# A change to a kernel

A Trainium2 kernel in raw Bass. Each change is traced through the code before it is run; then its result is given, and at the end why.

## The inputs

From the reference program:

~~~python
D_MODEL = 1024
BATCH = 1
SEQ = 256
DEPTH = 1
N_DIFF_HEADS = 4
DIFF_HEAD_DIM = 64
DIFF_V_DIM = 2 * DIFF_HEAD_DIM
DIFF_WIDTH = N_DIFF_HEADS * DIFF_V_DIM
N_MLSTM_HEADS = 4
MLSTM_QK_DIM = 64
MLSTM_V_DIM = 128
MLSTM_WIDTH = N_MLSTM_HEADS * MLSTM_V_DIM
MIX_WIDTH = DIFF_WIDTH + MLSTM_WIDTH
CONV_WIDTH = 4
CHUNK = 64
Q_BLOCK = 128
D_FF = 4 * D_MODEL
ROPE_THETA = 10000.0
EPS = 1e-6
IN_SIZES = (
    N_DIFF_HEADS * 2 * DIFF_HEAD_DIM,
    N_DIFF_HEADS * 2 * DIFF_HEAD_DIM,
    DIFF_WIDTH,
    N_MLSTM_HEADS * MLSTM_QK_DIM,
    N_MLSTM_HEADS * MLSTM_QK_DIM,
    MLSTM_WIDTH,
    MLSTM_WIDTH,
    N_MLSTM_HEADS,
    N_MLSTM_HEADS,
)
IN_WIDTH = sum(IN_SIZES)
IN_OFFSETS = tuple(int(o) for o in np.cumsum(IN_SIZES)[:-1])
CONV_CH = 2 * N_MLSTM_HEADS * MLSTM_QK_DIM
DEPTH_2 = 2
N_HEADS = 16
HEAD_DIM = D_MODEL // N_HEADS
ROPE_DIM = HEAD_DIM // 4
ROPE_THETA_2 = 500000.0
ATTN_SCALE = HEAD_DIM ** -0.5
N_DIL = len(DILATED_PAIRS)
BAND_BLOCK = 128
def setup_inputs(seed=0):
    out = dict(first_inputs(seed))
    for name, value in second_inputs(seed + 1).items():
        if name != "x":
            out[name + "_2"] = value
    return out
def setup_inputs(seed=0):
    import zlib
    import numpy as np
    out = dict(_drawn_inputs(seed))
    spreads = {}
    factors = {'conv_b': 5.146,
     'b_igate': 8.0,
     'lambda_q2': 5.863,
     'lambda_k2': 8.0,
     'a_q_norm_2': 5.524,
     'a_k_norm_2': 6.022,
     'b_q_norm_2': 7.272,
     'b_k_norm_2': 7.165,
     'ffn_conv_b_2': 8.0,
     'lambda_q1': 8.0,
     'lambda_k1': 8.0}
    for name, (base, spread) in spreads.items():
        noise = np.random.default_rng([zlib.crc32(name.encode()), seed]).standard_normal(out[name].shape)
        drawn = base * np.exp(spread * noise) if base else spread * noise
        out[name] = __import__('jax').numpy.asarray(drawn.astype(out[name].dtype))
    for name, factor in factors.items():
        out[name] = (out[name] * factor).astype(out[name].dtype)
    return out
~~~

## The kernel

This version passes the check below. Parts that the changes do not touch are left out, as marked.

~~~python
from contextlib import ExitStack, contextmanager
import numpy as np
import concourse.bass as bass
import concourse.mybir as mybir
F32 = mybir.dt.float32
F32R = mybir.dt.float32r
ALU = mybir.AluOpType
ACT = mybir.ActivationFunctionType
AX = mybir.AxisListType
P = 128
S = 256
TOK = S // P
D = 1024
KT = D // P
HD = 64
# ... lines 16 to 26 left out
NG = 3
ROT = 16
# ... lines 29 to 80 left out
class Stage:
    def __init__(self, name, trips=1, uses=(), quarters=(), counts=None):
        self.name, self.trips, self.uses, self.quarters = name, trips, list(uses), list(quarters)
        self.counts = dict(counts or {})
        assert trips == 1 or len(self.quarters) % SLOTS == 0
class Plan:
# ... lines 87 to 114 left out
    def filled(self, s, name, i=0):
        bank, n = s.use[name]
        return self.at(s, ("bank", bank), n + 1, i)
    def free(self, s, name, i=0):
        bank, n = s.use[name]
        return self.at(s, ("bank", bank), n, i)
    def slot(self, s, n):
        return (s.q0 + n) % SLOTS
    def turn(self, s, n, i=0, ahead=0):
        v = (s.q0 + n + ahead) // SLOTS
# ... lines 125 to 132 stand in the diff
def row_out_quarters():
    return [None] * 3 + ["r2"] + [None] * 3 + ["r3"]
def row_out_uses():
    return [("r0", 0), ("r2", 2), ("r1", 1), ("r3", 3)]
# ... lines 137 to 139 left out
        out += [(f"s{u}", u % 2), (f"p{u}", 2 + u % 2), (f"o{u}", 4 + u % 2)]
    return out
# ... lines 142 to 150 stand in the diff
        counts={"gates": 5, "lnf": 2, "gate_w": 2, "rot": 4, "cv": 4, "ecv": 1, "mqk": 2, "sig": 1, "dve_step": 16})
    diff_s = Stage("diff", uses=attention_uses(8),
# ... lines 153 to 156 left out
    mls = Stage("mlstm", uses=mls_uses, counts={"wm": 4, "oms": 4, "dve_step": 17, "act_step": 1, "orstd": 1, "osq": 1})
    proj_a = []
    q_a = []
    for g in range(NG):
# ... lines 161 to 163 left out
    half_a = Stage("half_a", trips=2, uses=proj_a + attention_uses(16), quarters=q_a,
# ... lines 165 to 171 left out
    def ffn(tag):
        up = {"cv": 4, "silu": 1, "u": 1, "uhi": 1, "ulo": 1, "dve_step": 4}
        return [
            Stage(f"ffn_{tag}_head", uses=up_names("a") + up_names("b"),
                  quarters=[None] * 3 + ["a3"] + [None] * 3 + ["b3"] + [None] * 2,
                  counts={k: 2 * v for k, v in up.items()}),
            Stage(f"ffn_{tag}_loop", trips=(U2 - 3) // 2, uses=up_names("a") + up_names("b"),
                  quarters=[None] * 3 + ["a3"] + [None] * 5 + ["b3"] + [None] * 2,
                  counts={k: 2 * v for k, v in up.items()}),
            Stage(f"ffn_{tag}_tail", uses=up_names("a") + acc,
                  quarters=[None] * 3 + ["a3"] + [None] * 3 + ["acc3"], counts=up),
        ]
    mlp_up = {"u": 1, "uhi": 1, "ulo": 1}
    stages = [
        Stage("load", counts={"dve_step": 5}),
        norm_stage("norm_in1"), in1, diff_s, mls,
# ... lines 188 to 194 stand in the diff
        Stage("mlp_tail", uses=acc, quarters=[None] * 3 + ["acc3"]),
        Stage("post_mlp", counts={"msq": 4, "pms": 1, "rstd": 1, "act_step": 1, "x_new": 2}),
# ... lines 197 to 207 stand in the diff
    return ap.rearrange("p (h s d) -> p h s d", h=heads, s=halves, d=dim)
def blocks_kernel(nc, ins, out, at_const, at_col, at_row):
    plan = make_plan()
    st = plan.stage
    at, filled, free = plan.at, plan.filled, plan.free
    with ExitStack() as ctx:
# ... lines 214 to 217 left out
        ps = ctx.enter_context(nc.psum_tensor("ps", [P, 8, 512], F32))
# ... lines 219 to 224 left out
        aT_hi = sb("aT_hi", [P, KT, S], F32R)
        aT_lo = sb("aT_lo", [P, KT, S], F32R)
# ... lines 227 to 249 left out
        atok = sb("atok", [P, 2, TOK, 4])
# ... lines 251 to 273 left out
        full = [sem(f"full{b}") for b in range(8)]
        drained = [sem(f"drained{b}") for b in range(8)]
# ... lines 276 to 284 left out
        def is_full(stg, name, i=0):
            return full[stg.use[name][0]], filled(stg, name, i)
        def is_drained(stg, name, i=0):
            return drained[stg.use[name][0]], filled(stg, name, i)
        def is_free(stg, name, i=0):
            return drained[stg.use[name][0]], free(stg, name, i)
        def bank(stg, name):
            return stg.use[name][0]
# ... lines 293 to 299 left out
        def after_sum(name, last):
            return [is_drained(st[name], last[t]) for t in range(TOK)]
# ... lines 302 to 322 left out
        def _(sp):
# ... lines 324 to 329 left out
            def load_cols(stg, i, n0, w, c0):
                for q in range(4):
                    sl = slice(c0, c0 + 512) if isinstance(c0, int) else bass.ds(c0, 512)
                    slot = plan.slot(stg, n0 + q)
                    if stg.q0 + n0 + q >= SLOTS:
                        sp.wait_ge(lo_done[slot], plan.turn(stg, n0 + q, i))
# ... lines 336 to 339 left out
            def load_rows(stg, i, n0, nq, w, t0):
                for q in range(nq):
                    slot = plan.slot(stg, n0 + q)
                    if stg.q0 + n0 + q >= SLOTS:
                        sp.wait_ge(lo_done[slot], plan.turn(stg, n0 + q, i))
                    r0 = (t0 + q) * P
# ... lines 346 to 394 left out
            for b, (t, h) in enumerate(((0, 0), (0, 1), (1, 0), (1, 1))):
                sp.wait_ge(*is_drained(st["ffn_b_tail"], f"acc{2 * t + h}"))
# ... lines 397 to 436 left out
        def _(pe):
# ... lines 438 to 440 left out
                return slot
            def signal(stg, n, ins_):
# ... lines 443 to 453 stand in the diff
                            if k == 0:
                                pe.wait_ge(*is_free(stg, names[t], i))
                            ah, al = (a[:, k, t * P:(t + 1) * P] for a in (aT_hi, aT_lo))
                            pe.matmul(o, ah, wh, start=(k == 0), stop=False)
                            pe.matmul(o, ah, wl, start=False, stop=False)
                            last = pe.matmul(o, al, wh, start=False, stop=(k == KT - 1))
                            if k == KT - 1:
# ... lines 461 to 471 stand in the diff
                            o = ps[:, bank(stg, names[f]), 0:S]
                            if k == 0:
                                pe.wait_ge(*is_free(stg, names[f], i))
                            pe.matmul(o, wh, aT_hi[:, k, :], start=(k == 0), stop=False)
                            pe.matmul(o, wh, aT_lo[:, k, :], start=False, stop=False)
                            last = pe.matmul(o, wl, aT_hi[:, k, :], start=False, stop=(k == KT - 1))
                            if k == KT - 1:
                                last.then_inc(full[bank(stg, names[f])], 1)
                    if q < 3:
                        signal(stg, n0 + q, last)
            def down(stg, i, n0, tiles, first=False, final=False):
                for f in tiles:
                    slot = await_weights(stg, n0 + f, i)
                    for t in range(TOK):
                        ah, al = (u[:, f * S + t * P:f * S + (t + 1) * P] for u in (u_hi, u_lo))
                        for h in range(2):
# ... lines 488 to 494 left out
                            if e0:
                                last.then_inc(full[2 * t + h], 1)
                    if not e0:
                        signal(stg, n0 + f, last)
            def turn(stg, src, order):
# ... lines 500 to 507 stand in the diff
                            m = const("perm_in")
                            o = o.rearrange("p (r t c) -> p r t c", t=TOK, c=8)[:, :, t, :]
                        else:
# ... lines 511 to 517 stand in the diff
            def attention(stg, units, i, probs, ready=None, prefix=""):
                units = list(units)
                n = len(units)
                for u in range(n + 2):
                    if u < n:
                        un = units[u]
                        b = bank(stg, f"s{u}")
# ... lines 525 to 527 left out
                        last.then_inc(full[b], 1)
                    if 1 <= u <= n:
                        v = u - 1
                        b = bank(stg, f"p{v}")
# ... lines 532 to 535 left out
                        last.then_inc(full[b], 1)
                    if u >= 2:
# ... lines 538 to 540 left out
                        pe.wait_ge(*is_drained(stg, f"p{v}", i))
# ... lines 542 to 545 left out
                        last.then_inc(full[b], 1)
            def turn_heads(stg, names, i, n_rot):
                pe.wait_ge(s["rot"], at(stg, "rot", n_rot, i))
                for h in range(2):
                    b = bank(stg, names[h])
# ... lines 551 to 554 left out
                                                xq[:, t, (2 * h + j) * P:(2 * h + j + 1) * P], ident)
                    last.then_inc(full[b], 1)
# ... lines 557 to 564 stand in the diff
                for k in range(KT):
                    o = ps[:, 7, t * 8:(t + 1) * 8]
                    ah, al = (a[:, k, t * P:(t + 1) * P] for a in (aT_hi, aT_lo))
                    gh, gl = (g_[:, k * 8:(k + 1) * 8] for g_ in (gt_hi, gt_lo))
                    pe.matmul(o, ah, gh, start=(k == 0), stop=False)
# ... lines 570 to 592 stand in the diff
            dense_rows(S_, 0, 20, ("mo0", "mo1"))
            S_ = st["diff"]
            for nm in ("qt0", "qt1", "kt0", "kt1", "dv0", "dv1"):
                pe.wait_ge(*is_drained(st["in1"], nm))
# ... lines 597 to 600 left out
            for nm in ("mv0", "mv1"):
                pe.wait_ge(*is_drained(st["in1"], nm))
            sel = const("sel", "p (h c) -> p h c", dict(h=NH1))
            for h in range(NH1 + 1):
                if h < NH1:
                    pe.wait_ge(*is_free(S_, f"m{h}"))
                    pe.matmul(ps[:, 6, 0:S], sel[0:4, h, :], gm[0:4, 6, :], start=True, stop=True).then_inc(full[6], 1)
                    r0 = (h % 2) * HD
                    pe.wait_ge(*is_free(S_, f"s{h}"))
                    kk, qq = mqkT[r0:r0 + HD, 2 + h // 2, :], mqkT[r0:r0 + HD, h // 2, :]
                    pe.matmul(ps[:, 7, 0:S], kk[:, 0:P], qq, start=True, stop=True)
                    pe.matmul(ps[:, 7, S:S + P], kk[:, P:S], qq[:, P:S], start=True, stop=True).then_inc(full[7], 1)
                if h >= 1:
                    g = h - 1
                    b = bank(S_, f"o{g}")
                    pe.wait_ge(*is_free(S_, f"o{g}"))
                    pe.wait_ge(*is_drained(S_, f"s{g}"))
                    pe.matmul(ps[:, b, 0:129], pts[:, g % 2, 0:P], vm(0)[:, g, 0:129], start=True, stop=True)
                    pe.matmul(ps[:, b, 256:385], pts[:, g % 2, P:2 * P], vm(0)[:, g, 0:129], start=True, stop=False)
                    pe.matmul(ps[:, b, 256:385], pts[:, g % 2, 2 * P:3 * P], vm(1)[:, g, 0:129],
                              start=False, stop=True).then_inc(full[b], 1)
            pe.wait_ge(s["osq"], at(st["mlstm"], "osq", 1))
# ... lines 623 to 641 stand in the diff
            S_ = st["mlp_loop"]
            with trips(pe, S_) as i:
                dense_cols(S_, i, 0, A4)
                await_hidden(S_, 0, i)
                down(S_, i, 4, range(4))
# ... lines 647 to 656 stand in the diff
                    turn_heads(S_, (f"kt{g}0", f"kt{g}1"), i, 4 * g + 4)
                g = groups - 1
                for nm in (f"v{g}0", f"v{g}1", f"kt{g}0", f"kt{g}1"):
# ... lines 660 to 669 stand in the diff
                S_ = st[f"ffn_{tag}_loop"]
                with trips(pe, S_) as i:
                    dense_cols(S_, i, 0, A4)
                    await_hidden(S_, 0, i)
                    down(S_, i, 4, range(2))
                    dense_cols(S_, i, 6, B4)
                    await_hidden(S_, 1, i)
                    down(S_, i, 10, range(2))
                S_ = st[f"ffn_{tag}_tail"]
                dense_cols(S_, 0, 0, A4)
                await_hidden(S_, 0, 0)
                down(S_, 0, 4, range(2))
# ... lines 682 to 692 stand in the diff
            turn(st["turn_a"], o_sb, "out")
# ... lines 694 to 704 stand in the diff
            turn(st["turn_b"], o_sb, None)
            project_out("out_b", "turn_b")
            ffn("b")
        @block.scalar
        def _(act):
            chain = Chain(act, "act_step")
            LN_EXP = "natural_log_exp_and_others"
            def split(stg, n, i=0):
# ... lines 713 to 717 left out
                act.activation(w_hi[:, slot, :], w_in[:, slot, :], ACT.Copy).then_inc(hi_done[slot], 1)
            def splits(stg, ns, i=0):
                for n in ns:
                    split(stg, n, i)
            def rsqrt(dst, src, tmp, key):
                chain.link(act.activation(tmp, src, ACT.Ln, bias=EPS))
                act.activation(dst, tmp, ACT.Exp, scale=-0.5).then_inc(s[key], 1)
            def turned(stg, gain):
# ... lines 726 to 732 stand in the diff
                act.activation(hid[:].rearrange("p a b -> p (a b)"), x[:, 0, :], ACT.Square, scale=D ** -0.5,
                               accum_out=stat("ms", 2)[:, 0:1]).then_inc(s["ms"], 1)
# ... lines 735 to 738 left out
                act.activation(xn[:, 1, :], x[:, 1, :], ACT.Copy, scale=stat("rstd", 2)[:, 1:2]).then_inc(s["xn"], 1)
                chain.leave()
                turned(stg, gain)
            def post_norm(name, out_stage, names):
                stg = st[name]
                chain.enter(stg, 0)
                for n, nm in enumerate(names):
                    act.wait_ge(*is_full(out_stage, nm))
# ... lines 747 to 753 left out
            def attention(stg, units, i, outs_raw=False):
                units = list(units)
                n = len(units)
                for u in range(n + 1 + (outs_raw and 1)):
                    if u < n:
                        un = units[u]
                        act.wait_ge(*is_drained(stg, f"s{u}", i))
                        if u >= 2 and not outs_raw:
                            act.wait_ge(*is_full(stg, f"p{u - 2}", i))
# ... lines 763 to 770 left out
                    if 1 <= u <= n:
                        v = u - 1
                        act.wait_ge(*is_full(stg, f"p{v}", i))
                        if v >= 2:
                            act.wait_ge(*is_full(stg, f"o{v - 2}", i))
                        W = units[v]["tiles"] * P
                        b = bank(stg, f"p{v}")
                        act.activation(pts[:, v % 2, 0:W], ps[:, b, 0:W], ACT.Copy).then_inc(drained[b], 1)
                    if outs_raw and u >= 2:
# ... lines 780 to 782 left out
                        act.wait_ge(*is_full(stg, f"o{v}", i))
                        o = o_sb[:, un["tok"], un["head"] * P:(un["head"] + 1) * P]
                        act.activation(o, ps[:, b, 0:P], ACT.Copy).then_inc(drained[b], 1)
            def evac_v(stg, name, i, dst, src=None):
                act.wait_ge(*is_full(stg, name, i))
                b = bank(stg, name)
                src = ps[:, b, :] if src is None else src
                act.activation(dst, src, ACT.Copy).then_inc(drained[b], 1)
            def evac_q(stg, name, i, j0, scale):
                act.wait_ge(*is_full(stg, name, i))
# ... lines 793 to 798 left out
                last.then_inc(drained[b], 1)
            def evac_k(stg, name, i, j0, scale):
                act.wait_ge(*is_full(stg, name, i))
                b = bank(stg, name)
                act.activation(kT[:, j0:j0 + 2, :], ps[:, b, :].rearrange("p (j s) -> p j s", j=2), ACT.Copy,
                               scale=scale).then_inc(drained[b], 1)
            act.preload_act_table_set(LN_EXP)
            S_ = st["norm_in1"]
            act.wait_ge(s["const_in"], 48)
            norm(S_, col("g_mix"), [(s["x_in"], 16)] * TOK)
            for slot in range(SLOTS):
                act.wait_ge(loaded[slot], 16)
                act.activation(w_hi[:, slot, :], w_in[:, slot, :], ACT.Copy).then_inc(hi_done[slot], 1)
                if slot == 0:
                    act.wait_ge(s["gate_in"], 16)
                    act.activation(gt_hi[:], gt_in[:], ACT.Copy).then_inc(s["gate_w"], 1)
            act.wait_ge(s["lam"], 1)
            act.activation(stat("elam", 2), stat("dots", 2), ACT.Exp).then_inc(s["lam"], 1)
# ... lines 817 to 831 stand in the diff
                act.activation(hid[:, f, :], ps[:, 4 + f, 0:S], ACT.Identity, scale=col("cw1", f * 4 + 3),
                               bias=col("cb1", f)).then_inc(s["cv"], 1)
# ... lines 834 to 839 stand in the diff
            act.wait_ge(s["const_ready"], 2)
            for j in range(2):
# ... lines 842 to 848 left out
            for t in range(TOK):
                act.wait_ge(*is_full(S_, f"mo{t}"))
                act.activation(sqb[:, t, :], ps[:, 4 + t, :], ACT.Exp, scale=-1.0).then_inc(drained[4 + t], 1)
# ... lines 852 to 858 left out
            act.wait_ge(*is_drained(st["in1"], "gate_m"))
            for h in range(NH1):
                act.wait_ge(*is_drained(S_, f"m{h}"))
# ... lines 862 to 872 left out
            def relu_rows(stg, i, names, first):
                for f in range(4):
                    act.wait_ge(*is_full(stg, names[f], i))
                    act.activation(hid[:, f, :], ps[:, 4 + f, 0:S], ACT.Relu).then_inc(drained[4 + f], 1)
            def hidden_hi(stg, i, n, W=4 * S):
                act.wait_ge(s["u"], at(stg, "u", n, i))
                act.activation(u_hi[:, 0:W], u32[:, 0:W], ACT.Copy).then_inc(s["uhi"], 1)
            A4, B4 = [f"a{f}" for f in range(4)], [f"b{f}" for f in range(4)]
# ... lines 881 to 896 left out
            def project_heads(S_, i, groups, layer):
                n = [0]
                def head_norms(names):
                    for t in range(TOK):
                        act.wait_ge(*is_full(S_, names[t], i))
                        if n[0] >= 2:
                            act.wait_ge(s["ms8"], at(S_, "ms8", n[0] - 1, i))
                        act.activation(sqb[:, t, :], ps[:, bank(S_, names[t]), :], ACT.Square,
                                       scale=HD ** -0.5).then_inc(s["sq"], 1)
                        n[0] += 1
                        act.wait_ge(s["ms8"], at(S_, "ms8", n[0], i))
                        rsqrt(stat(f"rs8{t}", 8), stat(f"ms8{t}", 8), stat(f"ln8{t}", 8), "rs8")
                for g in range(groups):
                    q0 = g * 12
                    splits(S_, range(q0, q0 + 4), i)
                    head_norms((f"q{g}0", f"q{g}1"))
                    splits(S_, range(q0 + 4, q0 + 8), i)
                    for j in range(2):
                        evac_q(S_, f"qt{g}{j}", i, g * 4 + 2 * j, gq[:, 2 * (layer * 3 + g):2 * (layer * 3 + g) + 1])
                    head_norms((f"k{g}0", f"k{g}1"))
                    splits(S_, range(q0 + 8, q0 + 12), i)
                    for t in range(TOK):
                        evac_v(S_, f"v{g}{t}", i, vv[:, t, g * 512:(g + 1) * 512])
                    for j in range(2):
                        evac_k(S_, f"kt{g}{j}", i, g * 4 + 2 * j, gq[:, 2 * (layer * 3 + g) + 1:2 * (layer * 3 + g) + 2])
            def ffn(tag, layer):
                W = 2 * S
                cw = col(f"cw2{tag}").rearrange("p (j c) -> p j c", c=16)
                def convolve(stg, i, names, j, n):
                    for f in range(4):
                        act.wait_ge(*is_full(stg, names[f], i))
                        sc = cw[:, bass.ds(j, 1), 4 * f + 2:4 * f + 3].rearrange("p a b -> p (a b)")
                        bi = cw[:, bass.ds(j, 1), 4 * f + 3:4 * f + 4].rearrange("p a b -> p (a b)")
                        act.activation(hid[:, f, :], ps[:, 4 + f, 0:S], ACT.Identity, scale=sc, bias=bi).then_inc(s["cv"], 1)
                    for f in range(2):
                        act.wait_ge(*is_drained(stg, names[f], i))
# ... lines 933 to 990 left out
        def _(dve):
            chain = Chain(dve, "dve_step")
            link = chain.link
            def split(stg, n, i=0):
# ... lines 995 to 998 left out
                dve.tensor_tensor(w_lo[:, slot, :], w_in[:, slot, :], w_hi[:, slot, :].bitcast(F32),
                                  ALU.subtract).then_inc(lo_done[slot], 1)
            def splits(stg, ns, i=0):
                for n in ns:
                    split(stg, n, i)
            def turned(stg, gain):
# ... lines 1005 to 1013 stand in the diff
                                         op0=ALU.mult, op1=ALU.add,
# ... lines 1015 to 1018 left out
                turned(stg, gain)
            def post_norm(name, gain):
# ... lines 1021 to 1026 left out
                for b in range(4):
                    t, h = divmod(b, 2)
                    sl = slice(h * 512, (h + 1) * 512)
                    dve.scalar_tensor_tensor(out=xn[:, t, sl], in0=ps[:, b, :], scalar=stat("prstd", 2)[:, t:t + 1],
                                             in1=row(gain)[:, sl], op0=ALU.mult, op1=ALU.mult).then_inc(drained[b], 1)
                for t in range(TOK):
                    for h in range(2):
                        b = 2 * t + h
                        sl = slice(h * 512, (h + 1) * 512)
                        if h == 0:
                            dve.wait_ge(drained[b + 1], at(stg, ("bank", b + 1), 0))
# ... lines 1038 to 1040 left out
            def add_rows(stg, names):
                for b in range(4):
                    t, h = divmod(b, 2)
                    dve.wait_ge(*is_full(stg, names[b]))
                    sl = slice(h * 512, (h + 1) * 512)
                    dve.tensor_tensor(x[:, t, sl], ps[:, b, :], x[:, t, sl], ALU.add).then_inc(drained[b], 1)
            def attention(stg, units, i, lag_out=2):
# ... lines 1048 to 1050 left out
                for u in range(n + 2):
                    if u < n:
                        un = units[u]
                        dve.wait_ge(*is_full(stg, f"s{u}", i))
# ... lines 1055 to 1062 left out
                        last.then_inc(drained[b], 1)
                    if 1 <= u <= n:
# ... lines 1065 to 1067 left out
                        if v >= 2 and not diff:
                            dve.wait_ge(*is_drained(stg, f"o{v - 2}", i))
                        link(dve.reciprocal(stat(f"rden{v % 2}", 2)[:, 0:nseg], stat(f"den{v % 2}", 2)[:, 0:nseg]))
                        if diff:
# ... lines 1072 to 1074 left out
                            if v >= 2:
                                dve.wait_ge(*is_full(stg, f"p{v - 2}", i))
# ... lines 1077 to 1081 left out
                    if u >= 2 and not diff:
                        v = u - 2
                        un = units[v]
                        dve.wait_ge(*is_full(stg, f"o{v}", i))
# ... lines 1086 to 1091 left out
                        last.then_inc(drained[b], 1)
# ... lines 1093 to 1096 left out
            def sum_square(stg, units, v):
                un = units[v]
                dve.wait_ge(*is_drained(stg, f"o{v}"))
# ... lines 1100 to 1112 left out
            dve.tensor_tensor(gt_lo[:], gt_in[:], gt_hi[:].bitcast(F32), ALU.subtract).then_inc(s["gate_w"], 1)
            for slot in range(SLOTS):
                dve.wait_ge(hi_done[slot], 1)
                dve.tensor_tensor(w_lo[:, slot, :], w_in[:, slot, :], w_hi[:, slot, :].bitcast(F32),
                                  ALU.subtract).then_inc(lo_done[slot], 1)
            lam = row("lambda").rearrange("p (v d) -> p v d", v=4)
            for j in range(2):
                last = dve.tensor_tensor_reduce(out=rt[:, j, 0:HD], in0=lam[:, 2 * j, :], in1=lam[:, 2 * j + 1, :],
                                                scale=1.0, scalar=0.0, op0=ALU.mult, op1=ALU.add,
# ... lines 1122 to 1146 left out
            def rotate_full(names, t):
                dve.wait_ge(*is_full(S_, names[t]))
                b = bank(S_, names[t])
                v = rope_view(ps[:, b, :], 8, 2, 32)
                a = rope_view(xq[:, t, :], 8, 2, 32)
                w = rope_view(sqb[:, t, :], 8, 2, 32)
                rp = const("rope1", "p (c t d) -> p c t d", dict(c=2, t=TOK))
                cos, sin = (rp[:, c, t, :].unsqueeze(1) for c in range(2))
                dve.tensor_tensor(xq[:, t, :].rearrange("p (h d) -> p h d", d=32),
                                  ps[:, b, :].rearrange("p (h d) -> p h d", d=32),
                                  cos.broadcast_to([P, 16, 32]), ALU.mult)
                dve.tensor_tensor(w[:, :, 0, :], v[:, :, 1, :], sin.broadcast_to([P, 8, 32]), ALU.mult)
                dve.tensor_tensor(w[:, :, 1, :], v[:, :, 0, :], sin.broadcast_to([P, 8, 32]), ALU.mult)\
                    .then_inc(drained[b], 1)
                dve.wait_ge(drained[b], filled(S_, names[t]))
# ... lines 1162 to 1171 stand in the diff
                .then_inc(drained[7], 1)
            dve.wait_ge(*is_drained(S_, "gate_t"))
# ... lines 1174 to 1180 stand in the diff
                .then_inc(s["gates"], 1)
            dve.wait_ge(s["gates"], at(S_, "gates", 3))
            link(dve.tensor_tensor(gm[0:4, 5, :], gi[:], gm[0:4, 4, :], ALU.subtract))
            dve.tensor_tensor_scan(gm[0:4, 6, :], gm[0:4, 5, :], gm[0:4, 5, :], 0.0, ALU.max, ALU.bypass)\
# ... lines 1185 to 1191 stand in the diff
                    ins_ = dve.scalar_tensor_tensor(out=hid[:, f, back:S], in0=ps[:, 4 + f, 0:S - back],
                                                    scalar=col("cw1", f * 4 + 3 - back), in1=hid[:, f, back:S],
# ... lines 1194 to 1196 left out
                    else:
                        ins_.then_inc(drained[4 + f], 1)
            dve.wait_ge(drained[7], filled(S_, "mqk3"))
            splits(S_, range(12, 16))
            dve.wait_ge(*is_full(S_, "qt0"))
            dve.wait_ge(*is_full(S_, "qt1"))
            for t in range(TOK):
                rotate_full(("dk0", "dk1"), t)
# ... lines 1205 to 1213 left out
            for t in range(TOK):
                dve.wait_ge(*is_drained(S_, f"mo{t}"))
# ... lines 1216 to 1226 left out
            def mlstm_head(g):
                b = bank(S_, f"o{g}")
                dve.wait_ge(*is_full(S_, f"o{g}"))
# ... lines 1230 to 1240 left out
                last.then_inc(drained[b], 1)
                dve.wait_ge(*is_drained(S_, f"o{g}"))
# ... lines 1243 to 1248 left out
            for h in range(NH1):
                dve.wait_ge(*is_full(S_, f"m{h}"))
                dve.tensor_tensor(sm[:, h % 2, 0:S], ps[:, 6, 0:S], ct, ALU.add)
                dve.tensor_tensor(sm[:, h % 2, S:S + P], ps[:, 6, P:S], ct[:, 0:P], ALU.add).then_inc(drained[6], 1)
                if h >= 1:
                    mlstm_head(h - 1)
                dve.wait_ge(*is_full(S_, f"s{h}"))
                dve.wait_ge(s["wm"], at(S_, "wm", h + 1))
                dve.tensor_tensor(pts[:, h % 2, 0:S + P], ps[:, 7, 0:S + P], prob[:, h % 2, 0:S + P], ALU.mult)\
                    .then_inc(drained[7], 1)
# ... lines 1259 to 1273 left out
            def square(stg, i, n, before):
                for f in range(4):
                    dve.wait_ge(*is_drained(stg, before[f], i))
# ... lines 1277 to 1285 left out
            A4, B4 = [f"a{f}" for f in range(4)], [f"b{f}" for f in range(4)]
# ... lines 1287 to 1302 left out
            def project_heads(S_, i, groups, layer):
                n = [0]
                def head_norms(names, which, j):
                    for t in range(TOK):
                        dve.wait_ge(s["sq"], at(S_, "sq", n[0] + 1, i))
                        dve.tensor_reduce(stat(f"ms8{t}", 8), sqb[:, t, :].rearrange("p (h d) -> p h d", d=HD),
                                          AX.X, ALU.add).then_inc(s["ms8"], 1)
                        n[0] += 1
                        dve.wait_ge(s["rs8"], at(S_, "rs8", n[0], i))
                        b = bank(S_, names[t])
                        xv = xq[:, t, :].rearrange("p (h d) -> p h d", d=HD)
                        dve.tensor_tensor(xv, ps[:, b, :].rearrange("p (h d) -> p h d", d=HD),
                                          stat(f"rs8{t}", 8).unsqueeze(2).broadcast_to([P, 8, HD]),
                                          ALU.mult).then_inc(drained[b], 1)
                        dve.wait_ge(*is_drained(S_, names[t], i))
                        T = tabs[:, j, t, :, :]
                        r1, r2 = (rt[:, c, :].rearrange("p (h d) -> p h d", d=ROT) for c in range(2))
                        dve.tensor_tensor(r1, xv[:, :, 0:ROT], T[:, 0, :].unsqueeze(1).broadcast_to([P, 8, ROT]), ALU.mult)
                        link(dve.tensor_tensor(r2, xv[:, :, 0:ROT], T[:, 1, :].unsqueeze(1).broadcast_to([P, 8, ROT]), ALU.mult))
                        dve.tensor_tensor(xv[:, :, 0:8], r1[:, :, 0:8], r2[:, :, 8:16], ALU.add)
                        dve.tensor_tensor(xv[:, :, 8:16], r1[:, :, 8:16], r2[:, :, 0:8], ALU.add)\
                            .then_inc(s["rot"], 1)
                for g in range(groups):
                    q0 = g * 12
                    splits(S_, range(q0, q0 + 4), i)
                    if g > 0:
                        for j in range(2):
                            dve.wait_ge(*is_full(S_, f"kt{g - 1}{j}", i))
                    head_norms((f"q{g}0", f"q{g}1"), 0, (layer * 3 + g) * 2)
                    splits(S_, range(q0 + 4, q0 + 8), i)
                    for j in range(2):
                        dve.wait_ge(*is_full(S_, f"qt{g}{j}", i))
                    head_norms((f"k{g}0", f"k{g}1"), 1, (layer * 3 + g) * 2 + 1)
                    splits(S_, range(q0 + 8, q0 + 12), i)
            def ffn(tag):
# ... lines 1338 to 1468 left out
~~~

## The check

Each version is built for the chip and then run in the instruction-level simulator with its race detector on. The run must end, and the outputs must be finite and agree with the reference within bounds. A version can fail by a data race, a semaphore race, a deadlock, NaN or inf, wrong values, a read of memory that it has not written, or a refusal by the build. The simulator fills memory that was never written with NaN and refuses most reads of bytes that still belong to an earlier tile. The race detector takes semaphore waits and drains, with what follows from them, as order. Queue order serves between TensorE's matmuls and transposes, except in the row-tile case below; on another engine it does not order a compute instruction's write after an earlier compute instruction's read, whatever the distance. It also counts as data races, when nothing orders them, two engines on one PSUM bank and 32-partition quadrant, reads included; two matmuls from different row tiles of one tiling mode into one bank and quadrant; and two Pool instructions in which different Q7 cores both read or both write the same 16 partitions, the cores being counted from each operand's start partition. A wait on an engine's compute instruction covers its earlier compute instructions. Most reads of SBUF or PSUM bytes last written under another tensor's name are refused, padding included.

## Change 1, to the kernel above

~~~diff
--- before.py
+++ after.py
@@ -125,8 +125,8 @@
         return v if s.trips == 1 else i * (len(s.quarters) // SLOTS) + v
 def up_names(tag):
     return [(f"{tag}{f}", 4 + f) for f in range(4)]
-def norm_stage(name, **more):
-    return Stage(name, uses=[(f"t{k}", k) for k in range(8)],
+def norm_stage(name, first_bank=0, **more):
+    return Stage(name, uses=[(f"t{k}", (first_bank + k) % 8) for k in range(8)],
                  counts={"hiT": 8, "ms": 2, "rstd": 1, "xn": 2, "act_step": 1, **more})
 def turn_stage(name, **more):
     return Stage(name, uses=[(f"t{k}", k) for k in range(8)], counts={"hiT": 8, **more})
@@ -142,9 +142,9 @@
 def make_plan():
     in1 = Stage(
         "in1",
-        uses=[("gate", 7), ("dq0", 0), ("dq1", 1), ("gate_t", 7), ("dk0", 2), ("dk1", 3)]
-        + [("mqk0", 4), ("mqk1", 5), ("mqk2", 6), ("gate_m", 7), ("mqk3", 7)]
-        + [("dv0", 0), ("dv1", 1), ("qt0", 6), ("qt1", 7), ("mv0", 2), ("mv1", 3)]
+        uses=[("dq0", 0), ("dq1", 1), ("gate", 7), ("dk0", 2), ("dk1", 3), ("gate_t", 7)]
+        + [("mqk0", 4), ("mqk1", 5), ("mqk2", 6), ("mqk3", 7)]
+        + [("dv0", 0), ("dv1", 1), ("gate_m", 4), ("qt0", 6), ("qt1", 7), ("mv0", 2), ("mv1", 3)]
         + [("kt0", 6), ("kt1", 7), ("mo0", 4), ("mo1", 5)],
         quarters=[None] * 3 + ["dq1"] + [None] * 3 + ["dk1"] + [None] * 3 + ["mqk3"]
         + [None] * 3 + ["dv1"] + [None] * 3 + ["mv1"] + [None] * 3 + ["mo1"],
@@ -188,7 +188,7 @@
         turn_stage("turn_mix"),
         Stage("out1", uses=row_out_uses(), quarters=row_out_quarters()),
         Stage("post_mix", counts={"msq": 4, "pms": 1, "rstd": 1, "act_step": 1, "x_new": 2}),
-        norm_stage("norm_mlp"),
+        norm_stage("norm_mlp", 4),
         Stage("mlp_head", uses=up_names("a") + up_names("b"),
               quarters=[None] * 3 + ["a3"] + [None] * 3 + ["b3"] + [None] * 4, counts={k: 2 * v for k, v in mlp_up.items()}),
         Stage("mlp_loop", trips=U1 - 2, uses=up_names("a"), quarters=[None] * 3 + ["a3"] + [None] * 4, counts=mlp_up),
@@ -197,11 +197,11 @@
         norm_stage("norm_a"), half_a,
         turn_stage("turn_a"),
         Stage("out_a", uses=row_out_uses(), quarters=row_out_quarters()),
-        norm_stage("norm_ffn_a"), *ffn("a"),
+        norm_stage("norm_ffn_a", 4), *ffn("a"),
         norm_stage("norm_b"), half_b,
         turn_stage("turn_b"),
         Stage("out_b", uses=row_out_uses(), quarters=row_out_quarters()),
-        norm_stage("norm_ffn_b"), *ffn("b"),
+        norm_stage("norm_ffn_b", 4), *ffn("b"),
     ]
     return Plan(stages)
 def rope_view(ap, heads, halves, dim):
@@ -443,11 +443,13 @@
                 by = stg.released[n]
                 if not isinstance(by, str):
                     ins_.then_inc(used[by[0][1]], 1)
-            def dense_rows(stg, i, n0, names):
+            def dense_rows(stg, i, n0, names, turned=None):
                 for q in range(4):
                     slot = await_weights(stg, n0 + q, i)
                     for kk in range(2):
                         k = 2 * q + kk
+                        if turned:
+                            pe.wait_ge(*is_drained(st[turned], f"t{k}"))
                         wh, wl = (w[:, slot, kk * 512:(kk + 1) * 512] for w in (w_hi, w_lo))
                         for t in range(TOK):
                             o = ps[:, bank(stg, names[t]), :]
@@ -461,11 +463,13 @@
                                 last.then_inc(full[bank(stg, names[t])], 1)
                     if q < 3:
                         signal(stg, n0 + q, last)
-            def dense_cols(stg, i, n0, names):
+            def dense_cols(stg, i, n0, names, turned=None):
                 for q in range(4):
                     slot = await_weights(stg, n0 + q, i)
                     for kk in range(2):
                         k = 2 * q + kk
+                        if turned:
+                            pe.wait_ge(*is_drained(st[turned], f"t{k}"))
                         for f in range(4):
                             c0 = kk * 512 + f * P
                             wh, wl = (w[:, slot, c0:c0 + P] for w in (w_hi, w_lo))
@@ -500,8 +504,9 @@
                 for k in range(KT):
                     if stg is not st["norm_in1"]:
                         pe.wait_ge(*is_free(stg, f"t{k}"))
+                    b = bank(stg, f"t{k}")
                     for t in range(TOK):
-                        o = ps[:, k, 0:S]
+                        o = ps[:, b, 0:S]
                         if order is None:
                             m, o = ident, o[:, t * P:(t + 1) * P]
                         elif order == "in":
@@ -511,7 +516,7 @@
                             m = const("perm_out")
                             o = o.rearrange("p (r t c) -> p r t c", t=TOK, c=2)[:, :, t, :]
                         last = pe.transpose(o, src[:, t, k * P:(k + 1) * P], m)
-                    last.then_inc(full[k], 1)
+                    last.then_inc(full[b], 1)
             def norm(stg, order=None):
                 pe.wait_ge(s["xn"], at(stg, "xn", 2))
                 turn(stg, xn, order)
@@ -557,8 +562,7 @@
             pe.wait_ge(s["const_in"], 48)
             norm(st["norm_in1"])
             S_ = st["in1"]
-            for k in range(KT):
-                pe.wait_ge(*is_drained(st["norm_in1"], f"t{k}"))
+            dense_rows(S_, 0, 0, ("dq0", "dq1"), "norm_in1")
             pe.wait_ge(s["gate_w"], at(S_, "gate_w", 2))
             pe.wait_ge(*is_free(S_, "gate"))
             for t in range(TOK):
@@ -570,23 +574,22 @@
                     pe.matmul(o, ah, gl, start=False, stop=False)
                     last = pe.matmul(o, al, gh, start=False, stop=(k == KT - 1))
             last.then_inc(full[7], 1)
-            dense_rows(S_, 0, 0, ("dq0", "dq1"))
+            dense_rows(S_, 0, 4, ("dk0", "dk1"))
             pe.wait_ge(*is_drained(S_, "gate"))
             for gi in range(2):
                 for t in range(TOK):
                     last = pe.transpose(ps[0:4, 7, gi * S + t * P:gi * S + (t + 1) * P],
                                         gtok[:, t, 4 * gi:4 * gi + 4], ident)
             last.then_inc(full[7], 1)
-            dense_rows(S_, 0, 4, ("dk0", "dk1"))
+            dense_cols(S_, 0, 8, ("mqk0", "mqk1", "mqk2", "mqk3"))
+            dense_rows(S_, 0, 12, ("dv0", "dv1"))
             pe.wait_ge(s["gates"], at(S_, "gates", 5))
             pe.wait_ge(*is_free(S_, "gate_m"))
             for j, r in enumerate((5, 7)):
                 for t in range(TOK):
-                    last = pe.transpose(ps[:, 7, (j * 2 + t) * 4:(j * 2 + t) * 4 + 4],
+                    last = pe.transpose(ps[:, 4, (j * 2 + t) * 4:(j * 2 + t) * 4 + 4],
                                         gm[0:4, r, t * P:(t + 1) * P], ident[0:4, 0:4])
-            last.then_inc(full[7], 1)
-            dense_cols(S_, 0, 8, ("mqk0", "mqk1", "mqk2", "mqk3"))
-            dense_rows(S_, 0, 12, ("dv0", "dv1"))
+            last.then_inc(full[4], 1)
             turn_heads(S_, ("qt0", "qt1"), 0, 2)
             dense_rows(S_, 0, 16, ("mv0", "mv1"))
             turn_heads(S_, ("kt0", "kt1"), 0, 4)
@@ -623,19 +626,15 @@
             turn(st["turn_mix"], o_sb, None)
             def project_out(name, turned):
                 stg = st[name]
-                for k in range(KT):
-                    pe.wait_ge(*is_drained(st[turned], f"t{k}"))
-                dense_rows(stg, 0, 0, ("r0", "r2"))
+                dense_rows(stg, 0, 0, ("r0", "r2"), turned)
                 dense_rows(stg, 0, 4, ("r1", "r3"))
             project_out("out1", "turn_mix")
             norm(st["norm_mlp"])
-            for k in range(KT):
-                pe.wait_ge(*is_drained(st["norm_mlp"], f"t{k}"))
             def await_hidden(stg, n, i):
                 pe.wait_ge(s["ulo"], at(stg, "ulo", n, i))
             A4, B4 = [f"a{f}" for f in range(4)], [f"b{f}" for f in range(4)]
             S_ = st["mlp_head"]
-            dense_cols(S_, 0, 0, A4)
+            dense_cols(S_, 0, 0, A4, "norm_mlp")
             dense_cols(S_, 0, 4, B4)
             await_hidden(S_, 1, 0)
             down(S_, 0, 8, range(4), first=True)
@@ -647,10 +646,10 @@
             S_ = st["mlp_tail"]
             await_hidden(S_, 0, 0)
             down(S_, 0, 0, range(4), final=True)
-            def project_heads(S_, i, groups):
+            def project_heads(S_, i, groups, turned):
                 for g in range(groups):
                     n = g * 12
-                    dense_rows(S_, i, n, (f"q{g}0", f"q{g}1"))
+                    dense_rows(S_, i, n, (f"q{g}0", f"q{g}1"), turned if g == 0 else None)
                     dense_rows(S_, i, n + 4, (f"k{g}0", f"k{g}1"))
                     turn_heads(S_, (f"qt{g}0", f"qt{g}1"), i, 4 * g + 2)
                     dense_rows(S_, i, n + 8, (f"v{g}0", f"v{g}1"))
@@ -660,10 +659,8 @@
                     pe.wait_ge(*is_drained(S_, nm, i))
             def ffn(tag):
                 norm(st[f"norm_ffn_{tag}"])
-                for k in range(KT):
-                    pe.wait_ge(*is_drained(st[f"norm_ffn_{tag}"], f"t{k}"))
                 S_ = st[f"ffn_{tag}_head"]
-                dense_cols(S_, 0, 0, A4)
+                dense_cols(S_, 0, 0, A4, f"norm_ffn_{tag}")
                 dense_cols(S_, 0, 4, B4)
                 await_hidden(S_, 1, 0)
                 down(S_, 0, 8, range(2), first=True)
@@ -682,11 +679,9 @@
                 await_hidden(S_, 1, 0)
                 down(S_, 0, 6, range(2), final=True)
             norm(st["norm_a"], "in")
-            for k in range(KT):
-                pe.wait_ge(*is_drained(st["norm_a"], f"t{k}"))
             S_ = st["half_a"]
             with trips(pe, S_) as i:
-                project_heads(S_, i, NG)
+                project_heads(S_, i, NG, "norm_a")
                 attention(S_, units_a(), i, prob, "prob")
             for b in (4, 5):
                 pe.wait_ge(drained[b], at(st["turn_a"], ("bank", b), 0))
@@ -694,11 +689,9 @@
             project_out("out_a", "turn_a")
             ffn("a")
             norm(st["norm_b"])
-            for k in range(KT):
-                pe.wait_ge(*is_drained(st["norm_b"], f"t{k}"))
             S_ = st["half_b"]
             with trips(pe, S_) as i:
-                project_heads(S_, i, 1)
+                project_heads(S_, i, 1, "norm_b")
                 attention(S_, units_b(), i, prob, "prob")
             for b in (4, 5):
                 pe.wait_ge(drained[b], at(st["turn_b"], ("bank", b), 0))
@@ -726,7 +719,7 @@
                 for k in range(KT):
                     act.wait_ge(*is_full(stg, f"t{k}"))
                     g = 1.0 if gain is None else gain[:, k:k + 1]
-                    act.activation(aT_hi[:, k, :], ps[:, k, 0:S], ACT.Copy, scale=g).then_inc(s["hiT"], 1)
+                    act.activation(aT_hi[:, k, :], ps[:, bank(stg, f"t{k}"), 0:S], ACT.Copy, scale=g).then_inc(s["hiT"], 1)
             def norm(stg, gain, x_ready):
                 chain.enter(stg, 0)
                 act.wait_ge(*x_ready[0])
@@ -817,15 +810,11 @@
             S_ = st["in1"]
             chain.enter(S_, 0)
             splits(S_, range(0, 4))
+            splits(S_, range(4, 8))
             act.wait_ge(s["gates"], at(S_, "gates", 2))
             act.activation(gm[0:4, 2, :], gm[0:4, 1, :], ACT.Exp).then_inc(s["lnf"], 1)
             act.wait_ge(s["lnf"], at(S_, "lnf", 1))
             act.activation(gm[0:4, 3, :], gm[0:4, 2, :], ACT.Ln, bias=1.0).then_inc(s["lnf"], 1)
-            splits(S_, range(4, 8))
-            act.wait_ge(*is_full(S_, "gate_m"))
-            act.activation(atok[:, 0, :, :], ps[:, 7, 0:8].rearrange("p (t h) -> p t h", t=2), ACT.Copy)
-            act.activation(atok[:, 1, :, :], ps[:, 7, 8:16].rearrange("p (t h) -> p t h", t=2), ACT.Exp,
-                           scale=-1.0).then_inc(drained[7], 1)
             splits(S_, range(8, 12))
             for f in range(4):
                 act.wait_ge(*is_full(S_, f"mqk{f}"))
@@ -834,6 +823,10 @@
             splits(S_, range(12, 16))
             for t in range(TOK):
                 evac_v(S_, f"dv{t}", 0, vv[:, t, 0:512])
+            act.wait_ge(*is_full(S_, "gate_m"))
+            act.activation(atok[:, 0, :, :], ps[:, 4, 0:8].rearrange("p (t h) -> p t h", t=2), ACT.Copy)
+            act.activation(atok[:, 1, :, :], ps[:, 4, 8:16].rearrange("p (t h) -> p t h", t=2), ACT.Exp,
+                           scale=-1.0).then_inc(drained[4], 1)
             for f in range(4):
                 act.wait_ge(*is_drained(S_, f"mqk{f}"))
             act.activation(u32[:], hid[:].rearrange("p a b -> p (a b)"), ACT.Exp, scale=-1.0).then_inc(s["ecv"], 1)
@@ -1005,9 +998,10 @@
                 for k in range(KT):
                     dve.wait_ge(s["hiT"], at(stg, "hiT", k + 1))
                     g = 1.0 if gain is None else gain[:, k:k + 1]
-                    dve.scalar_tensor_tensor(out=aT_lo[:, k, :], in0=ps[:, k, 0:S], scalar=g,
+                    b = bank(stg, f"t{k}")
+                    dve.scalar_tensor_tensor(out=aT_lo[:, k, :], in0=ps[:, b, 0:S], scalar=g,
                                              in1=aT_hi[:, k, :].bitcast(F32), op0=ALU.mult,
-                                             op1=ALU.subtract).then_inc(drained[k], 1)
+                                             op1=ALU.subtract).then_inc(drained[b], 1)
             def norm(stg, gain, x_ready):
                 dve.wait_ge(*x_ready[1])
                 dve.tensor_tensor_reduce(out=u32[:], in0=x[:, 1, :], in1=x[:, 1, :], scale=1.0 / D, scalar=0.0,
@@ -1162,10 +1156,11 @@
                 dve.tensor_tensor(a[:, :, 0, :], a[:, :, 0, :], w[:, :, 0, :], ALU.subtract)
                 dve.tensor_tensor(a[:, :, 1, :], a[:, :, 1, :], w[:, :, 1, :], ALU.add).then_inc(s["rot"], 1)
             splits(S_, range(0, 4))
+            for t in range(TOK):
+                rotate_full(("dq0", "dq1"), t)
             dve.wait_ge(*is_full(S_, "gate"))
             dve.tensor_copy(gtok[:], ps[:, 7, 0:16].rearrange("p (t g) -> p t g", t=2)).then_inc(drained[7], 1)
-            for t in range(TOK):
-                rotate_full(("dq0", "dq1"), t)
+            splits(S_, range(4, 8))
             dve.wait_ge(*is_full(S_, "gate_t"))
             link(dve.tensor_scalar(gi[:], ps[0:4, 7, 0:S], col("b_i", 0)[0:4, :], None, ALU.add))
             dve.tensor_scalar(gm[0:4, 7, :], ps[0:4, 7, S:2 * S], col("b_f", 0)[0:4, :], None, ALU.add)\
@@ -1174,7 +1169,7 @@
             dve.tensor_scalar(gm[0:4, 0, :], gm[0:4, 7, :], 0.0, None, ALU.min).then_inc(s["gates"], 1)
             link(dve.tensor_scalar(gm[0:4, 6, :], gm[0:4, 7, :], 0.0, None, ALU.max))
             dve.tensor_tensor(gm[0:4, 1, :], gm[0:4, 0, :], gm[0:4, 6, :], ALU.subtract).then_inc(s["gates"], 1)
-            splits(S_, range(4, 8))
+            splits(S_, range(8, 12))
             dve.wait_ge(s["lnf"], at(S_, "lnf", 2))
             link(dve.tensor_tensor(gm[0:4, 3, :], gm[0:4, 0, :], gm[0:4, 3, :], ALU.subtract))
             dve.tensor_tensor_scan(gm[0:4, 4, :], gm[0:4, 3, :], gm[0:4, 3, :], 0.0, ALU.add, ALU.bypass)\
@@ -1185,7 +1180,6 @@
                 .then_inc(s["gates"], 1)
             dve.wait_ge(s["gates"], at(S_, "gates", 4))
             dve.tensor_tensor(gm[0:4, 7, :], gm[0:4, 4, :], gm[0:4, 6, :], ALU.add).then_inc(s["gates"], 1)
-            splits(S_, range(8, 12))
             for f in range(4):
                 dve.wait_ge(s["cv"], at(S_, "cv", f + 1))
                 for back in (1, 2, 3):
~~~

### Trace

1. Hunks in order.
 - `norm_stage` gains `first_bank`; t{k} uses bank `(first_bank + k) % 8`.
 - `in1` uses are reordered; `gate_m` moves from bank 7 to bank 4, after mqk0.
 - `norm_mlp`, `norm_ffn_a` and `norm_ffn_b` start at bank 4.
 - `dense_rows` and `dense_cols` gain `turned`, a wait per k on drained of t{k}.
 - `turn` writes and signals `bank(stg, f"t{k}")`.
 - PE in1 order becomes dq, gate, dk, gate_t, mqk, dv, gate_m, qt.
 - The wait loops over all t{k} go from in1, project_out, mlp, ffn, half_a and half_b.
 - ACT `turned` reads the mapped bank. In1 splits 4-7 move before the gates wait, and the `atok` reads move after the dv evacuation, on bank 4.
 - DVE `turned` uses the mapped bank. The dq rotation precedes the gate copy, splits 4-7 precede gate_t, and splits 8-11 precede the lnf wait.

2. Bank tallies. Bank 7 is now used by gate, gate_t, mqk3, qt1, kt1. Bank 4 is used by mqk0, gate_m, mo0. PE issues them in exactly that order: gate after dq, gate_t after dk, mqk, then gate_m after dv, with mo last. Counting from the norm's single use of each bank (value 1), `filled` on bank 7 is gate 2, gate_t 3, mqk3 4; on bank 4 it is mqk0 2, gate_m 3, mo0 4. `drained[4]` gets mqk0 from DVE's third tap, gate_m from ACT's `.then_inc(drained[4], 1)`, and mo0 from `drained[4 + t]`. The numbers match the list.

3. Do the norm stages agree across engines? With first bank 4, k=0 is bank 4, k=3 is bank 7, k=4 is bank 0, k=7 is bank 3. PE writes `ps[:, b, 0:S]` and increments `full[b]`; ACT waits `is_full(stg, f"t{k}")` and reads the same bank; DVE reads `ps[:, b, 0:S]` and increments `drained[b]`. Every bank still gets one use per norm, so later start-of-stage values such as `at(st["turn_a"], ("bank", b), 0)` keep their meaning.

4. Is aT complete where the matmul reads it? At k=0 PE waits for t0 drained. DVE increments that after writing `aT_lo[:, 0, :]`, and it waited for `hiT` k+1, so ACT's `aT_hi[:, 0, :]` is covered too. At k=4 the wait names t4, at k=7 t7. Both matmul forms read only index k, and all three matmuls come after the wait. The second projection of a stage has no `turned`, but the first has already waited for all eight.

5. Can the early matmul hit a bank still read by ACT or DVE? For in1, dq0 and dq1 take banks 0 and 1; `is_free` demands `drained[0]` and `drained[1]` at 1, which are t0 and t1. For project_out the banks are 0 and 2, so t2 must be drained. For mlp_head, `is_free` on a0..a3 means banks 4..7, which are t0..t3. ACT's read of each bank precedes its hiT increment and DVE's read precedes the drain, so two engines never share one. TensorE completes matmuls in program order (the Trainium skill, "TensorE: Matmul & The Clock Gate"), and all eight transposes are issued before the projection; no cycle arises.

6. Gate matmuls lost their explicit eight waits. They read all k of aT, but `dense_rows(S_, 0, 0, ("dq0", "dq1"), "norm_in1")` stands before them on PE and waits for every k. `gate_w` 2 and `is_free(gate)` (t7, drained[7] at 1) remain.

7. Looped waits: half_a runs two trips, with `turned` used at g=0 in each. The target is built with the default i=0, so trip 2 waits for a value already passed. The semaphores are compared by ge and each use increments upwards; the wait passes without depending on a new increment. half_b has the same form.

8. Weight splits. The constructor's multiples and the preloaded slots indicate that a split of n replaces quarter n after its release and feeds a later one; the body of `split` is omitted. With four slots: ACT splits 0-3 need dq matmuls; they feed dk. ACT splits 4-7 need dk, which needs only splits 0-3 and free banks 2, 3. DVE splits 0-3 precede the rotation, so dk is not held by it. DVE then copies gate, whose PE source follows dq. DVE splits 4-7 need ACT's; ACT has no gates wait ahead of them now. Gate_t needs only drained gate.

9. Continue to the scans. DVE reaches gates 2, ACT produces lnf 2, then ACT splits 8-11 once mqk3 is full. PE mqk needs splits 4-7 and banks 4-7 free; bank 7 needs gate_t drained, already given by DVE before gates 1. DVE's splits 8-11 sit before `dve.wait_ge(s["lnf"], ...2)`; they wait on ACT, which waits on nothing later from DVE. Would PE's gates-5 wait close a cycle? DVE reaches gates 5 using lnf only. PE has already issued mqk and dv, whose weights come from splits 8-11. No circle.

10. Gate_m on bank 4. Needed: `drained[4]` at 2, from DVE's conv of f=0. That needs cv 1, from ACT after mqk0 full. ACT runs on through splits 12-15 (dv1 full, issued before gate_m), dv evacuations, then waits for gate_m. DVE's earlier taps on the bank are covered by the wait on its last, and ACT's cv read by DVE's cv wait. PE therefore writes with both readers done. mo0 overwrites bank 4 only at `drained[4]` 3, ACT's second atok activation, which covers the first.

11. Does ACT's later `is_drained(S_, "mqk0")` meet the wrong increment? Its target is 2. The gate_m increment to 3 is made only after PE saw 2, so the DVE one always comes first, and conv output in `hid` is covered before the Exp.

12. atok readers: mlstm's ACT wait uses `is_drained(st["in1"], "gate_m")`, which resolves by name to `drained[4]` at 3. Other readers of `atok` are left out; ACT finishes it in in1 and its `wm` signals follow.

13. DVE buffers. `gm` rows: the scan into row 6 follows the gates 3 wait, covering the read for row 1; row 7 is rewritten after gates 4. Split writes touch only w_lo. The rotation writes xq and sqb; PE waited for `const_in` 48 before the transposes, so full dq0 carries the rope table. Rotating dk still follows full qt0 and qt1, and PE reached those after rot 2. The order and number of `link` calls are unchanged.

14. Operands: the gate_m transposes write `ps[:, 4, 0:16]` in one bank as before in 7; ACT and DVE read PSUM with one PSUM input. No GpSimd access, no new allocation. Acc banks 0-3 hold t4..t7 in norm_mlp, and A4 waited for all of them before `down`.

15. Weighing: no failing access follows from printed lines. The riskiest new access is the gate_m transpose into bank 4 straight after the convolution; `pe.wait_ge(*is_free(S_, "gate_m"))` closes it. Next is the early projection, closed by `is_drained(st[turned], f"t{k}")` with `is_free`. The remaining doubt lies in omitted split and Plan lines. The forecast is a pass.

Verdict before the run: it passes the check (chance of passing: 90 in 100).

### Result

The version passed the check.

## Why change 1 passed

A near version deadlocked:

~~~text
DeadlockException: Deadlock detected!
simulate(): machine quiescent with 27 timeline(s) still parked — deadlock:
  core 0 I-1208: parked on SemWait { wait: SyncWait { sync_type: semaphore, id: 115, ant_name: Some("drained7"), wait_mode: sem_ge_imm, wait_value: Some(4), wait_reg: None }, receive_overhead_ns: 29 }
  core 0 I-5376: parked on SemWait { wait: SyncWait { sync_type: semaphore, id: 107, ant_name: Some("full7"), wait_mode: sem_ge_imm, wait_value: Some(5), wait_reg: None }, receive_overhead_ns: 8 }
[cut]
~~~

From that version to this one (the hunks that bear on the fault; 3 others are left out):

~~~diff
--- before.py
+++ after.py
@@ -144,6 +144,6 @@
         "in1",
         uses=[("dq0", 0), ("dq1", 1), ("gate", 7), ("dk0", 2), ("dk1", 3), ("gate_t", 7)]
-        + [("mqk0", 4), ("mqk1", 5), ("mqk2", 6), ("mqk3", 7), ("gate_m", 7)]
-        + [("dv0", 0), ("dv1", 1), ("qt0", 6), ("qt1", 7), ("mv0", 2), ("mv1", 3)]
+        + [("mqk0", 4), ("mqk1", 5), ("mqk2", 6), ("mqk3", 7)]
+        + [("dv0", 0), ("dv1", 1), ("gate_m", 4), ("qt0", 6), ("qt1", 7), ("mv0", 2), ("mv1", 3)]
         + [("kt0", 6), ("kt1", 7), ("mo0", 4), ("mo1", 5)],
         quarters=[None] * 3 + ["dq1"] + [None] * 3 + ["dk1"] + [None] * 3 + ["mqk3"]
@@ -583,12 +583,12 @@
             last.then_inc(full[7], 1)
             dense_cols(S_, 0, 8, ("mqk0", "mqk1", "mqk2", "mqk3"))
+            dense_rows(S_, 0, 12, ("dv0", "dv1"))
             pe.wait_ge(s["gates"], at(S_, "gates", 5))
             pe.wait_ge(*is_free(S_, "gate_m"))
             for j, r in enumerate((5, 7)):
                 for t in range(TOK):
-                    last = pe.transpose(ps[:, 7, (j * 2 + t) * 4:(j * 2 + t) * 4 + 4],
+                    last = pe.transpose(ps[:, 4, (j * 2 + t) * 4:(j * 2 + t) * 4 + 4],
                                         gm[0:4, r, t * P:(t + 1) * P], ident[0:4, 0:4])
-            last.then_inc(full[7], 1)
-            dense_rows(S_, 0, 12, ("dv0", "dv1"))
+            last.then_inc(full[4], 1)
             turn_heads(S_, ("qt0", "qt1"), 0, 2)
             dense_rows(S_, 0, 16, ("mv0", "mv1"))
@@ -811,13 +811,9 @@
             chain.enter(S_, 0)
             splits(S_, range(0, 4))
+            splits(S_, range(4, 8))
             act.wait_ge(s["gates"], at(S_, "gates", 2))
             act.activation(gm[0:4, 2, :], gm[0:4, 1, :], ACT.Exp).then_inc(s["lnf"], 1)
             act.wait_ge(s["lnf"], at(S_, "lnf", 1))
             act.activation(gm[0:4, 3, :], gm[0:4, 2, :], ACT.Ln, bias=1.0).then_inc(s["lnf"], 1)
-            splits(S_, range(4, 8))
-            act.wait_ge(*is_full(S_, "gate_m"))
-            act.activation(atok[:, 0, :, :], ps[:, 7, 0:8].rearrange("p (t h) -> p t h", t=2), ACT.Copy)
-            act.activation(atok[:, 1, :, :], ps[:, 7, 8:16].rearrange("p (t h) -> p t h", t=2), ACT.Exp,
-                           scale=-1.0).then_inc(drained[7], 1)
             splits(S_, range(8, 12))
             for f in range(4):
@@ -828,4 +824,8 @@
             for t in range(TOK):
                 evac_v(S_, f"dv{t}", 0, vv[:, t, 0:512])
+            act.wait_ge(*is_full(S_, "gate_m"))
+            act.activation(atok[:, 0, :, :], ps[:, 4, 0:8].rearrange("p (t h) -> p t h", t=2), ACT.Copy)
+            act.activation(atok[:, 1, :, :], ps[:, 4, 8:16].rearrange("p (t h) -> p t h", t=2), ACT.Exp,
+                           scale=-1.0).then_inc(drained[4], 1)
             for f in range(4):
                 act.wait_ge(*is_drained(S_, f"mqk{f}"))
~~~

The easiest place to break is the bank that `gate_m` reuses. Here it is `("gate_m", 4)`, after `mqk0`. PE's `is_free` asks drained4 >= 2, which the DVE convolution of `mqk0` gives. That needs ACT's first `cv`, and ACT reaches it before `act.wait_ge(*is_full(S_, "gate_m"))`, now placed after the `dv` evacuations.

The near version put `gate_m` on bank 7 after `mqk3`. The counts there are norm 1, gate 2, gate_t 3, mqk3 4, gate_m 5. PE therefore waited for drained7 >= 4 before its transposes, as I-1208 shows; likely this is that PE wait. ACT's wait for `gate_m` stood before `splits(S_, range(8, 12))` and the convolution loop, so it needed full7 >= 5, the value on which I-5376 is parked. Drained7 reaches 4 only when DVE finishes convolving `mqk3`, which needs `cv` 4 from that same ACT queue, behind its wait.

The deciding rule comes from the code and the message: an in-order ACT queue must not wait for a bank's next use before doing its own part in draining the previous one. The new ACT order breaks the ring; the new bank depends on `mqk0`, not `mqk3`. Bank 4 together with the old ACT order was not run.

On a chip. No chip run of this version is shown, and a pass in the simulator leaves that open.

The trace in hindsight. The forecast was right. Step 10 decided it, by following drained4 = 2 back to `cv` 1 ahead of ACT's `gate_m` wait; step 9 supplies `gates` 5.

Step 5 is false in "all eight transposes": there are eight banks but 16 transposes, two per k.

Step 9 is false in "DVE reaches gates 5 using lnf only": `splits(S_, range(8, 12))` also stands ahead, so ACT's splits and full `mqk3` are needed. It is also false in "mqk and dv, whose weights come from splits 8-11": by step 8's own numbering mqk's come from splits 4-7, and only dv's from 8-11.

Step 8 rested on the omitted `split` body and an assumed four slots, and step 12 on unseen `atok` readers. The pass settles both doubts for this check.

To carry over. When an accumulator bank is given to a new use between two old ones, list what drains the previous use, engine by engine, and check that no engine in that chain waits for the new use first.
